# A change to a kernel

A Trainium2 kernel in Tile. Each change is traced through the code before it is run; then its result is given, and at the end why.

## The reference

~~~python
import numpy as np
def setup_inputs():
    batch, n_heads, seq, head_dim = 8, 12, 1024, 64
    return {
        "attn_weights": np.random.randn(batch, n_heads, seq, seq).astype(np.float32),
        "v": np.random.randn(batch, n_heads, seq, head_dim).astype(np.float32),
    }
def reference(attn_weights: np.ndarray, v: np.ndarray) -> np.ndarray:
    return np.einsum('bhqs,bhsd->bhqd', attn_weights, v).astype(np.float32)
import numpy as _np_drawn
_drawn = setup_inputs
def setup_inputs():
    _np_drawn.random.seed(5946337)
    return _drawn()
~~~

## The kernel

This version passes the check below.

~~~python
from contextlib import ExitStack
import concourse.bass as bass
import concourse.tile as tile
from concourse import bass_utils, mybir
from concourse.bass import ds, ts
from concourse._compat import with_exitstack
@with_exitstack
def kernel_body(
    ctx: ExitStack,
    tc: tile.TileContext,
    attn_weights: bass.AP,
    v: bass.AP,
    out: bass.AP,
):
    nc = tc.nc
    fp32 = mybir.dt.float32
    bf16 = mybir.dt.bfloat16
    PE, DVE, ACT = (getattr(mybir.EngineType, x) for x in ("PE", "DVE", "Activation"))
    B, H, Q, S = attn_weights.shape
    D = v.shape[-1]
    NH = B * H
    P = 128
    VH = 4
    VP = P // VH
    G = Q // VP // 2
    GH = G // 2
    HP = P // 2
    KW = S // (2 * P)
    SB = S // P
    V8 = 2 * VH
    VB = S // (P // V8) // SB
    VR = 32
    NV = NH // VH
    NU = 2 * NV
    HELD_FROM = NV - 10
    BY_SYNC = NV - 6
    NO = 8 + 2
    V_SLOT = 4
    V_AT_ONCE = 4
    V_LOADS = {2: 2, **{q: V_AT_ONCE for q in range(V_AT_ONCE, NV, V_AT_ONCE)}}
    HALVED = NU - 2
    BURSTS = {8: ((0, 8),), 16: ((8, 2), (10, 4))}
    ENDS = [2 * q + 2 for q in BURSTS] + [HALVED]
    WHOLE = [n - m for m, n in zip([0] + ENDS, ENDS)]
    def slot(q):
        return q % NO // 2
    attn_q = attn_weights.rearrange("b (hq four) (p r) s -> (b hq) (four p) (r s)", four=VH, p=VP)
    out_h = out.rearrange("b h q d -> (b h) q d")
    def out_n(q, fours):
        return out_h[ds(q * VH, fours * VH)].rearrange(
            "(n eight) (p r) d -> (eight p) n (r d)", eight=V8, p=P // V8
        )
    v_h = v.rearrange("b h q d -> (b h) q d")
    def v_n(q, fours):
        return v_h[ds(q * VH, fours * VH)].rearrange(
            "(n eight) (p r) d -> (eight p) n (r d)", eight=V8, p=P // V8
        )
    def on_dve(g):
        return g % 8 in (0, 2, 4, 5, 7)
    def count_of(g):
        return sum(on_dve(x) == on_dve(g) for x in range(g + 1))
    PER_DVE = sum(on_dve(g) for g in range(G))
    PER_ACT = G - PER_DVE
    s_end = nc.alloc_semaphore("s_end")
    sem = tc.alloc_semaphore
    sb = lambda name, shape, dt: nc.alloc_sbuf_tensor(name, shape, dt).ap()
    ident = sb("ident", [P, P], fp32)
    spread = sb("spread", [P, V8, P + VB - 1], bf16)
    abf = [sb(f"abf{i}", [P, G, S], bf16) for i in range(2)]
    at = sb("at", [P, G, KW, P, 2], bf16)
    vr = sb("vr", [P, V_AT_ONCE // 2, VB, SB * D], bf16)
    vbf = sb("vbf", [P, SB, VH, D], bf16)
    ot = sb("ot", [P, GH, P], fp32)
    osb = sb("osb", [P, NO // 2, 4 * G, D], fp32)
    v32 = osb[:, V_SLOT // 2, ds(0, 2 * G)].rearrange("p r d -> p (r d)")
    v_first = v_n(0, 2)[:, 0].rearrange("p (half x) -> p half x", half=2)
    vr_first = vr[:, 0].rearrange("p (half b) x -> p half (b x)", half=2)
    bank = [nc.alloc_psum_tensor(f"bank{i}", [P, 512], fp32).ap() for i in range(8)]
    pt = [b.rearrange("p (k j) -> p k j", k=KW) for b in bank[:4]]
    po = bank[4:6]
    px = bank[6:8]
    s_abf = [sem(f"s_abf{i}") for i in range(2)]
    s_second = {n: sem(f"s_second{n}") for n in range(HALVED, NU)}
    s_v0, s_v, s_cast = sem("s_v0"), sem("s_v"), sem("s_cast")
    s_osb = sem("s_osb")
    s_held = sem("s_held")
    s_t = {True: sem("s_t_dve"), False: sem("s_t_act")}
    s_sp, s_m = sem("s_sp"), sem("s_m")
    s_back = sem("s_back")
    s_cp = [sem(f"s_cp{g}") for g in range(G - 4)]
    s_last, s_ot, s_vbf = sem("s_last"), sem("s_ot"), sem("s_vbf")
    s_out, s_fin = sem("s_out"), sem("s_fin")
    s_const, s_vr = sem("s_const"), sem("s_vr")
    s_half, s_free = sem("s_half"), sem("s_free")
    nc.sync.dma_start(out=v32, in_=v_first[:, 0])
    with tc.tile_critical(sync_engine=mybir.EngineType.Pool, no_gpsimd_drain=True):
        pe = nc.tensor
        def transpose_g(a, g, n):
            if g >= 4:
                pe.wait_ge(s_cp[g - 4], n)
            words = a[:, g].bitcast(fp32).rearrange("p (c k) -> p k c", k=KW)
            for k in range(KW):
                last = pe.matmul(
                    out=pt[g % 4][:, k],
                    lhsT=words[:, k],
                    rhs=ident,
                    is_transpose=True,
                    start=(k == 0),
                    stop=(k == KW - 1),
                )
            last.then_inc(s_t[on_dve(g)])
        def spread_v(n, banks):
            for pair in ((0, 2), (1, 3)):
                for b in range(VB):
                    for h in pair:
                        j = n % 2 * VH + h
                        rows = ds(j * (P // V8) // VR * VR, VR)
                        last = pe.matmul(
                            out=banks[h],
                            lhsT=spread[rows, j, ds(VB - 1 - b, P)],
                            rhs=vr[rows, n // 2, b],
                            start=(b == 0),
                            stop=(b == VB - 1),
                        )
                        if b == VB - 1:
                            last.then_inc(s_sp)
        def transpose_back():
            for j0 in range(0, GH, 4):
                for j in range(4):
                    last = pe.matmul(
                        out=px[j0 // 4][:, ds(j * P, P)],
                        lhsT=ot[:, j0 + j],
                        rhs=ident,
                        is_transpose=True,
                        start=(j == 0),
                        stop=(j == 3),
                    )
                last.then_inc(s_back)
        def multiply(outs, h, half):
            n = 0
            for kw in range(KW):
                for par in range(2):
                    last = pe.matmul(
                        out=outs,
                        lhsT=vbf[:, 2 * kw + par, h],
                        rhs=at[:, ds(half * GH, GH), kw, ds(h * VP, VP), par],
                        start=(n == 0),
                        stop=(n == SB - 1),
                    )
                    n += 1
            return last
        def pe_unit(i, n, both, loaded, it):
            pe.wait_ge(*loaded)
            for g in range(G):
                if g == GH:
                    pe.wait_ge(s_half, n)
                transpose_g(abf[i], g, n)
            pe.wait_ge(s_ot, both)
            if i == 0:
                pe.wait_ge(s_vr, it)
                which = pe.snap((it - 1) % V_AT_ONCE)
                with pe.If(which > 1):
                    with pe.If(which > 2):
                        spread_v(3, po + px)
                    with pe.Else():
                        spread_v(2, po + px)
                with pe.Else():
                    with pe.If(which > 0):
                        spread_v(1, po + px)
                    with pe.Else():
                        spread_v(0, po + px)
                pe.wait_ge(s_vbf, it * 4)
            transpose_back()
            pe.wait_ge(s_last, both)
            for hp in range(2):
                for h in range(2):
                    for half in range(2):
                        outs = po[hp][ds(half * D, D), ds(h * GH * VP, GH * VP)]
                        last = multiply(outs, 2 * hp + h, half)
                last.then_inc(s_m)
        pe.wait_ge(s_const, 4)
        with nc.Fori(1, NV + 1, 1, engines=(PE,)) as it:
            loaded = pe.snap(it * 16)
            second = pe.snap(it * 2)
            first = pe.snap(second - 1)
            both = pe.snap(it * 4)
            pe_unit(0, first, pe.snap(both - 2), (s_abf[0], loaded), it)
            pe_unit(1, second, both, (s_abf[1], loaded), it)
        pe.wait_ge(s_ot, 2 * (NU + 1))
        transpose_back()
        def engine(dve):
            eng = nc.vector if dve else nc.scalar
            copy = nc.vector.tensor_copy if dve else nc.scalar.copy
            per = PER_DVE if dve else PER_ACT
            e = 0 if dve else 1
            def spread_copy(h, ps, count):
                eng.wait_ge(s_sp, count)
                copy(
                    out=vbf[:, :, h], in_=ps.rearrange("p (k d) -> p k d", k=SB)
                ).then_inc(s_vbf)
            def back_copy(rows, n, k, count):
                eng.wait_ge(s_back, count)
                for pp in range(2):
                    last = copy(
                        out=rows[ds(n // 2 % 2 * HP, HP), ds(pp * 2 * G + n % 2 * G, G)].rearrange(
                            "p (half j) d -> p j half d", half=2
                        )[:, ds(4 * k, 4)],
                        in_=px[k][ds(pp * HP, HP)].rearrange(
                            "p (j half d) -> p j half d", half=2, d=D
                        ),
                    )
                return last
            def back_copies(rows, n, count, free=None):
                if free is not None:
                    eng.wait_ge(s_free, free)
                for k in range(2):
                    last = back_copy(rows, n, k, count + k + 1)
                last.then_inc(s_out)
            def copy_g(g, count):
                eng.wait_ge(s_t[dve], count)
                ins = copy(
                    out=at[:, g].rearrange("c k j two -> c (k j two)"),
                    in_=bank[g % 4].bitcast(bf16),
                )
                if g < G - 4:
                    ins.then_inc(s_cp[g])
                elif g == (G - 1 if dve else G - 2):
                    ins.then_inc(s_last)
            def product(count):
                eng.wait_ge(s_m, count)
                copy(
                    out=ot.rearrange("c j (pp h p) -> c h j pp p", pp=2, h=VH)[:, ds(2 * e, 2)],
                    in_=po[e].rearrange("c (h j p pp) -> c h j pp p", h=2, j=GH, pp=2),
                ).then_inc(s_ot)
            mine = [g for g in range(G) if on_dve(g) == dve]
            def unit(n, base, rows, free):
                of_t, of_sp, of_back, of_m = base
                for g in mine:
                    copy_g(g, of_t + (n * per + count_of(g)))
                if n % 2 == 0:
                    spread_copy(e, po[e], of_sp + (2 * n + 2 * e + 2))
                    spread_copy(2 + e, px[e], of_sp + (2 * n + 2 * e + 2))
                if not dve:
                    back_copies(rows, (n - 1) % un, of_back + 2 * n, free)
                product(of_m + (2 * n + e + 1))
            un = 4
            with nc.Fori(1, NU // un + 1, 1, engines=(DVE if dve else ACT,)) as it:
                base = [eng.snap(it * (un * k) - un * k) for k in (per, 2, 2, 2)]
                if dve:
                    for n in range(un):
                        unit(n, base, None, None)
                else:
                    now = eng.snap((it - 1) % (NO // 2))
                    before = eng.snap((it + (NO // 2 - 2)) % (NO // 2))
                    free = eng.snap(it + 0)
                    for n, q in enumerate((before, now, now, now)):
                        rows = osb[:, ds(q, 1)].rearrange("p one r d -> p (one r) d")
                        unit(n, base, rows, free if n == 1 else None)
            k = 1 - e
            back_copy(osb[:, slot(NV - 1)], NU - 1, k, 2 * NU + k + 1).then_inc(s_fin)
        nc.vector.memset(ident, 0.0).then_inc(s_const)
        nc.vector.memset(spread, 0.0).then_inc(s_const)
        for h in range(2):
            nc.vector.memset(ot[:, :, ds(h * HP, HP)], 0.0).then_inc(s_ot)
        for half in range(2):
            part = ds(half * (SB * D * VB // 4), SB * D * VB // 4)
            last = nc.vector.tensor_copy(out=vr_first[:, 0, part], in_=v32[:, part])
        last.then_inc(s_cast)
        engine(True)
        engine(False)
        nc.scalar.wait_ge(s_held, 16 * (BY_SYNC - HELD_FROM) // 2)
        pool = nc.gpsimd
        def load_attn(n):
            pieces = [(0, G)] if n < HALVED else [(0, GH), (GH, GH)]
            for g0, gn in pieces:
                pool.dma_start(
                    out=abf[n % 2][:, ds(g0, gn)].rearrange("p g s -> p (g s)"),
                    in_=attn_q[n // 2][:, ds((n % 2 * G + g0) * S, gn * S)],
                ).then_inc(s_abf[n % 2] if g0 == 0 else s_second[n], 16)
        def load_v(q, fours):
            pool.dma_start(
                out=vr[:, ds(q % V_AT_ONCE // 2, fours // 2)].rearrange("p n b x -> p n (b x)"),
                in_=v_n(q, fours),
            ).then_inc(s_v, 16)
        def store(q, fours, eng, done, ready=None):
            eng.wait_ge(s_out, ready or 2 * (q + fours) + 1)
            at_slot = osb[:, ds(slot(q), fours // 2)].rearrange("p n r d -> p n (r d)")
            eng.dma_start(
                out=out_n(q, fours), in_=at_slot,
                **({"single_packet": True} if eng is pool and fours == 2 else {}),
            ).then_inc(done, 16)
        def store_2(q):
            store(q, 2, pool, s_held)
        load_attn(0)
        pool.dma_start(out=vr_first[:, 1], in_=v_first[:, 1]).then_inc(s_v0, 16)
        load_attn(1)
        tc.wait_critical_data_deps()
        pool.wait_ge(s_const, 2)
        pool.affine_select(
            out=ident,
            in_=ident,
            compare_op=mybir.AluOpType.not_equal,
            fill=1.0,
            base=0,
            pattern=[[-1, P]],
            channel_multiplier=1,
        ).then_inc(s_const)
        pool.wait_ge(s_const, 3)
        pool.affine_select(
            out=spread,
            in_=spread,
            compare_op=mybir.AluOpType.not_equal,
            fill=1.0,
            base=VB - 1,
            pattern=[[-P, V8], [-1, P + VB - 1]],
            channel_multiplier=VB,
        ).then_inc(s_const)
        for n in range(NU - 2):
            q, i = n // 2, n % 2
            if i == 0 and q + 1 in V_LOADS:
                pool.wait_ge(s_sp, 4 * (q + 1))
                load_v(q + 1, V_LOADS[q + 1])
            pool.wait_ge(s_t[True], (n + 1) * PER_DVE)
            load_attn(n + 2)
            if i == 0 and q in BURSTS:
                for q0, fours in BURSTS[q]:
                    store(q0, fours, pool, s_osb)
        for q in range(HELD_FROM, BY_SYNC, 2):
            store_2(q)
        pool.drain()
        nc.sync.sem_inc(s_free, NO // 2)
        nc.sync.sem_inc(s_half, WHOLE[0])
        nc.sync.wait_ge(s_cast, 1)
        nc.sync.wait_ge(s_v0, 16)
        nc.sync.sem_inc(s_vr, 2)
        for k in range(1, NV // 2):
            stored = 2 * (k - 1)
            if stored in BURSTS:
                done = list(BURSTS).index(stored)
                nc.sync.wait_ge(s_osb, 16 * sum(len(BURSTS[x]) for x in BURSTS if x <= stored))
                nc.sync.sem_inc(s_free, sum(fours for _, fours in BURSTS[stored]) // 2)
                nc.sync.sem_inc(s_half, WHOLE[done + 1])
            if 2 * k in V_LOADS:
                nc.sync.wait_ge(s_v, 16 * (1 + list(V_LOADS).index(2 * k)))
                nc.sync.sem_inc(s_vr, V_LOADS[2 * k])
        for n in range(HALVED, NU):
            nc.sync.wait_ge(s_second[n], 16)
            nc.sync.sem_inc(s_half)
        nc.sync.wait_ge(s_osb, 16 * sum(len(x) for x in BURSTS.values()))
        for q in range(BY_SYNC, NV - 2, 2):
            store(q, 2, nc.sync, s_end)
        nc.sync.wait_ge(s_fin, 2)
        store(NV - 2, 2, nc.sync, s_end, NU)
    tc.close()
    tc.compile()
    nc.vector.wait_ge(s_end, 16 * (NV - BY_SYNC) // 2)
    nc.vector.sem_clear(s_end)
_INS = ['attn_weights', 'v']
_OUTS = [((8, 12, 1024, 64), 'float32')]
def kernel(**inputs):
    import numpy as _np
    import concourse.bacc as _bacc
    import concourse.tile as _tile
    from concourse import mybir as _mybir
    from concourse.bass_utils import run_bass_kernel_spmd as _run
    nc = _bacc.Bacc("TRN2", target_bir_lowering=False, num_devices=1)
    arrays, args = {}, []
    for name in _INS:
        a = _np.ascontiguousarray(inputs[name])
        if a.dtype.kind in "iu":
            a = a.astype(_np.int64)
        arrays[f"in_{name}_dram"] = a
        args.append(nc.dram_tensor(f"in_{name}_dram", a.shape, _mybir.dt.from_np(a.dtype), kind="ExternalInput").ap())
    for i, (shape, dtype) in enumerate(_OUTS):
        dt = _mybir.dt.from_np(_np.dtype(dtype))
        args.append(nc.dram_tensor(f"out_{i}_dram", shape, dt, kind="ExternalOutput").ap())
    with _tile.TileContext(nc) as tc:
        kernel_body(tc, *args)
    r = _run(nc, [arrays], core_ids=[0])
    got = tuple(r.results[0][f"out_{i}_dram"] for i in range(len(_OUTS)))
    return got[0]
~~~

## The check

Each version is built for the chip and then run in the instruction-level simulator with its race detector on. The run must end, and the outputs must be finite and agree with the reference within bounds. A version can fail by a data race, a semaphore race, a deadlock, NaN or inf, wrong values, a read of memory that it has not written, or a refusal by the build. The simulator fills memory that was never written with NaN and refuses most reads of bytes that still belong to an earlier tile. Tile gives a tile its slot at its first write; tiles of one tag take their slots in the order in which the code first writes them, while other ready work may be reordered; a deadlock over slots is found when the kernel is built.

## Change 1, to the kernel above

~~~diff
--- before.py
+++ after.py
@@ -178,14 +178,17 @@
                         outs = po[hp][ds(half * D, D), ds(h * GH * VP, GH * VP)]
                         last = multiply(outs, 2 * hp + h, half)
                 last.then_inc(s_m)
-        pe.wait_ge(s_const, 4)
-        with nc.Fori(1, NV + 1, 1, engines=(PE,)) as it:
-            loaded = pe.snap(it * 16)
-            second = pe.snap(it * 2)
-            first = pe.snap(second - 1)
-            both = pe.snap(it * 4)
-            pe_unit(0, first, pe.snap(both - 2), (s_abf[0], loaded), it)
-            pe_unit(1, second, both, (s_abf[1], loaded), it)
+        with nc.Fori(0, NV + 1, 1, engines=(PE,)) as it:
+            with pe.If(it > 0):
+                pe.wait_ge(s_const, 4)
+                second = pe.snap(it * 2)
+                pe_unit(
+                    0, pe.snap(second - 1), pe.snap(it * 4 - 2), (s_abf[0], pe.snap(it * 16)), it
+                )
+            with pe.If(it > 0):
+                pe_unit(
+                    1, pe.snap(it * 2), pe.snap(it * 4), (s_abf[1], pe.snap(it * 16)), it
+                )
         pe.wait_ge(s_ot, 2 * (NU + 1))
         transpose_back()
         def engine(dve):
~~~

### Trace

1. The diff has one hunk, in the PE stream.
   - `pe.wait_ge(s_const, 4)` moves from before the loop into the first guarded block.
   - `nc.Fori(1, NV + 1, 1, ...)` becomes `nc.Fori(0, NV + 1, 1, ...)`.
   - The call for unit 0 goes under `with pe.If(it > 0):`, with its count arguments snapped in place.
   - The call for unit 1 goes under a second `pe.If(it > 0)`, with fresh snaps.
   - The semaphores whose wait values are rewritten are `s_abf`, `s_cp`, `s_half`, `s_ot` and `s_last`. No buffer, bank or shape changes.

2. Constants: B*H = 96, so NV = 24 and NU = 48. G = 16, GH = 8, KW = 4, SB = 8, VB = 8. `mine` for VectorE is g%8 in (0,2,4,5,7), so PER_DVE = 10 and PER_ACT = 6. ENDS = [18, 34, 46], and WHOLE = [18, 16, 12].

3. Trip count. The old loop ran it = 1..24 and called two units a trip, 48 in all. The new one runs it = 0..24. Does trip 0 do any unit? Both calls sit under `it > 0`, which is false at 0, so no wait, matmul or increment is executed there. Trips 1..24 do 48 units, so the number of executed units stays equal to NU.

4. Arguments at it = 1. Unit 0 gets n = 2-1 = 1, both = 4-2 = 2, loaded = 16 on `s_abf[0]`. Unit 1 gets n = 2, both = 4, loaded = 16 on `s_abf[1]`. The old values were first = 1, both-2 = 2, second = 2, both = 4, loaded = 16. At it = 12 the new values are n = 23, both = 46, then n = 24, both = 48, loaded = 192. At it = 24 they are n = 47, both = 94, then n = 48, both = 96, loaded = 384. Each equals the old expression.

5. Can those waits all be met?
   - `s_ot`: two memsets give 2, and each unit's two `product` copies give 2 more. Unit 1 waits for 2, unit 2 for 4 and unit 48 for 96, so each needs only the memsets and the earlier units.
   - The final `pe.wait_ge(s_ot, 2 * (NU + 1))` needs 98 = 2 + 2*48, which is met.
   - `s_last`: g = 15 is VectorE's and g = 14 is ScalarE's, so there are 2 increments a unit and unit n waits for 2n.
   - `s_vbf`: 4 per even unit against `it * 4`.
   - `s_half`: 18 at the start, 34 after the first burst, 46 after the second, then one at a time to 48, against n.
   
   None of the incrementing lines moved, so no cycle appears here.

6. `s_const`. It is raised by two VectorE memsets and two Pool `affine_select`s, up to 4, and nothing lowers it. The first PE reader of `ident` is `transpose_g` in unit 0 of trip 1, and the wait stands directly before it in the same guarded block. Later trips repeat the wait on a value that stays at 4, so they pass at once. Does anything read `ident` or `spread` on trip 0? Nothing executes there. Unit 1 sits behind unit 0 on the same engine stream, so it is covered.

7. PSUM banks. The `pt` banks 0..3 are rewritten at g >= 4 after `s_cp[g - 4] >= n`. At g = 0..3 of a new unit the previous unit's `s_last` wait is what stands: those copies are g = 14 and g = 15, each the last of its engine's list. The Trainium skill's page on PSUM says the ScalarE and VectorE queues are strict FIFO and that matmuls start and complete in program order. The two units keep their order, since the second guard follows the first in the PE stream. `px` and `po` are taken after `s_ot >= both`, with the same numbers. No new bank pairing is created.

8. `v` selection. Inside unit 0, `which = pe.snap((it - 1) % V_AT_ONCE)` and `pe.wait_ge(s_vr, it)` are emitted within the guard. At it = 1, which is 0; at it = 2 it is 1; at it = 5 it is 0 again; at it = 24, 23 % 4 = 3. `s_vr` starts by rising by 2, and it covers it = 1 and 2. The results match the old loop. On it = 0 the expression would be -1 % 4, and `pe.snap(second - 1)` would be -1, but both are evaluated by register operations inside the skipped block.

9. Could a value snapped in the first block be stale in the second? The second block takes its own `pe.snap(it * 2)`, `pe.snap(it * 4)` and `pe.snap(it * 16)`. Should any of them share a register with the first block, both blocks run under the same condition on the same `it`, so the register has been set in that trip. Either reading gives the right count.

10. Nesting and the loop value. The old code already nests `pe.If` two deep inside the loop; the new one adds a level. A guard without an Else is a plain skip. Does a static range of `it` that starts at 0 make the builder object to -1 in `(it - 1) % V_AT_ONCE` or in the wait value? The deciding lines are left out, and the Trainium skill does not say. The kernel writes `(it + (NO // 2 - 2)) % (NO // 2)` in the ScalarE loop, a form that stays positive, which leaves a small doubt about refusal.

11. Other engines. VectorE and ScalarE still loop 1..12 with un = 4, hence 48 units. Pool and SyncE streams are static. Their waits on `s_t`, `s_sp`, `s_m` and `s_back` count PE increments whose number and order are unchanged: `s_sp` 4 a trip, `s_m` 2 a unit, `s_back` 2 a unit plus the closing 2. A wait that could be met by another increment does not arise.

12. Weighing. Every executed instruction on trips 1..24 carries the old operands and the old counts, and the added trip executes only the loop and two comparisons. The riskiest new access is the first read of `ident` after the moved wait, closed by `pe.wait_ge(s_const, 4)` at the head of the same block. What remains is a refusal by the builder over the range that now includes 0, which no printed line supports. The forecast is that the version passes.

Verdict before the run: it passes the check (chance of passing: 69 in 100).

### Result

The version was refused by the build.

~~~text
negative_wait: it waits on a semaphore against a negative constant, or a register that may be negative, for which a chip waits for ever: leave such a wait out: ['PE_tmp_152', 'PE_tmp_87']
loaded_wait: it waits on a semaphore against a value that is loaded from memory and that nothing bounds; a chip waits for ever on a negative one: load it with value_load(min_val=, max_val=), which asserts them, or wait against max(value, 0): ['PE_tmp_152', 'PE_tmp_87']
~~~

## Trying a fix

The build says that `PE_tmp_87` and `PE_tmp_152`, each a register that a wait uses, may be negative. Its second line names the same two registers. No printed line maps those names to snaps; they are likely unit 0's two counts. `nc.Fori(0, NV + 1, 1, ...)` set this off: at it = 0, `second - 1` is -1 and `it * 4 - 2` is -2, and they feed the waits on `s_cp`, `s_half`, `s_ot` and `s_last`. The guard skips those waits at run time, but the refusal indicates that it does not narrow the range. Unit 1's counts never fall below 0. A repair must keep every value of `it` at 1 or more. Placing the idle trip last does that for all these waits at once and keeps both guarded blocks, the extra trip and the moved constant wait.

~~~diff
--- before.py
+++ after.py
@@ -179,6 +179,6 @@
                         last = multiply(outs, 2 * hp + h, half)
                 last.then_inc(s_m)
-        with nc.Fori(0, NV + 1, 1, engines=(PE,)) as it:
-            with pe.If(it > 0):
+        with nc.Fori(1, NV + 2, 1, engines=(PE,)) as it:
+            with pe.If(it < NV + 1):
                 pe.wait_ge(s_const, 4)
                 second = pe.snap(it * 2)
@@ -186,5 +186,5 @@
                     0, pe.snap(second - 1), pe.snap(it * 4 - 2), (s_abf[0], pe.snap(it * 16)), it
                 )
-            with pe.If(it > 0):
+            with pe.If(it < NV + 1):
                 pe_unit(
                     1, pe.snap(it * 2), pe.snap(it * 4), (s_abf[1], pe.snap(it * 16)), it
~~~

With `it` from 1 to 25, the smallest counts are 1 and 2, so no wait can take a negative value. Trips 1 to 24 run the 48 units with their old counts, and trip 25 skips both blocks, so no wait beyond the last increment is executed. The remaining risk is that the build loses the bounds of registers set inside a guarded block, which the second line of the message could hint at. The arithmetic favours a pass. Chance of passing: 77 in 100.

The patched version passed the check.

The pass bears out that keeping `it` at 1 or more satisfies the build; which register holds which count stays likely, and no chip run was made. The patch only satisfies the build: the guard already skipped the negative waits at `it` = 0, and the 48 units execute the same waits with the same counts as before. Given up are the start at 0 and the idle trip's place in front. "A repair must keep every value of `it` at 1 or more" is too strong: only the wait values need a bound.

## Why change 1 failed

The rule, taken from the message, is that a register used as a wait value may not be possibly negative. The guard did not satisfy it here, although it skips trip 0. Before the change, the loop start of 1 protected the same arithmetic. The patch restores that start and makes the bound provable; it corrects no executed count. How `loaded_wait` arises is not shown, since the printed code loads no such value from memory.

On a chip. The build refuses this version, so no program exists and nothing reaches a chip.

The trace in hindsight. Step 8 found that `pe.snap(second - 1)` "would be -1" at `it` = 0 and closed it because "both are evaluated by register operations inside the skipped block". That assumed, unchecked, that the build judges a wait value under its guard. The -2 of `pe.snap(it * 4 - 2)` was never written down; step 4 ran only `it` = 1, 12 and 24.

Step 10 asked the right question, of `(it - 1) % V_AT_ONCE`, which is no wait value, and also of "the wait value", but it named only -1, never the -2, and left the answer to unseen lines. A printed hint was that the passing loop starts at 1, and the patched version, whose loop starts there again, passes with the subtractions left in. Step 12 dismissed a refusal as something that "no printed line supports". The refusal rule itself appears only in the message.

The counts in steps 3 to 7 stand on recount, and no second fault showed.

To carry over. When a change widens a loop's range, evaluate every register used as a wait value over the whole new range, both ends included, even inside an `If` that skips a trip, because this build refuses a wait whose register may be negative.
